# A change to a kernel

A Trainium2 kernel in raw Bass. Each change is traced through the code before it is run; then its result is given, and at the end why.

## The inputs

From the reference program:

~~~python
D_MODEL = 2048
BATCH = 1
SEQ = 256
DEPTH = 1
HEAD_DIM = 64
ATTN_WIDTH = D_MODEL // 2
N_Q_HEADS = ATTN_WIDTH // HEAD_DIM
N_KV_HEADS = N_Q_HEADS // 4
GQA_GROUP = N_Q_HEADS // N_KV_HEADS
N_BRANCH = 3
CMP_LEN = 32
CMP_STRIDE = 16
CMP_OVERLAP = CMP_LEN // CMP_STRIDE
SLC_LEN = 64
SLC_TOPK = 16
WINDOW = 512
Q_BLOCK = 64
CONV_CHANNELS = D_MODEL - ATTN_WIDTH
CONV_TAPS = 31
D_MIX = ATTN_WIDTH + CONV_CHANNELS
D_FF = ((8 * D_MODEL // 3 + 255) // 256) * 256
FFN_CONV_TAPS = 3
N_BUCKETS = 32
MAX_DISTANCE = 128
NORM_EPS = 1e-6
NEG_INF = -1e30
Q_COLS = ATTN_WIDTH
KV_COLS = N_BRANCH * 2 * N_KV_HEADS * HEAD_DIM
GATE_COLS = N_BRANCH * N_Q_HEADS
CONV_IN_COLS = 2 * CONV_CHANNELS
IN_COLS = Q_COLS + KV_COLS + GATE_COLS + CONV_IN_COLS
MLA_HEADS = 8
MLA_Q_RANK = 512
MLA_KV_RANK = 256
MLA_NOPE_DIM = 128
MLA_ROPE_DIM = 64
MLA_QK_DIM = MLA_NOPE_DIM + MLA_ROPE_DIM
MLA_V_DIM = 128
MLA_WIDTH = MLA_HEADS * MLA_V_DIM
ROPE_THETA = 10000.0
Q_BLOCK_2 = 128
def setup_inputs(seed=0):
    out = dict(first_inputs(seed))
    for name, value in second_inputs(seed + 1).items():
        if name != "x":
            out[name + "_2"] = value
    return out
def setup_inputs(seed=0):
    import zlib
    import numpy as np
    out = dict(_drawn_inputs(seed))
    spreads = {}
    factors = {'mix_norm_g': 4.098,
     'conv_b': 4.257,
     'conv_ln_g': 4.16,
     'conv_ln_b': 8.0,
     'ffn_norm_g': 3.388,
     'ffn_conv_b': 6.464,
     'b_ada_2': 2.714,
     'g_pre_mix_2': 3.229,
     'g_post_mix_2': 5.002,
     'g_q_2': 8.0,
     'g_kv_2': 8.0,
     'g_gla_2': 18.528,
     'g_pre_ffn_2': 4.539,
     'g_post_ffn_2': 21.602}
    for name, (base, spread) in spreads.items():
        noise = np.random.default_rng([zlib.crc32(name.encode()), seed]).standard_normal(out[name].shape)
        drawn = base * np.exp(spread * noise) if base else spread * noise
        out[name] = __import__('jax').numpy.asarray(drawn.astype(out[name].dtype))
    for name, factor in factors.items():
        out[name] = (out[name] * factor).astype(out[name].dtype)
    return out
~~~

## The kernel

This version passes the check below. Parts that the changes do not touch are left out, as marked.

~~~python
import concourse.bass as bass
from concourse import mybir
from contextlib import ExitStack
import numpy as np
F32 = mybir.dt.float32
F32R = mybir.dt.float32r
I32 = mybir.dt.int32
ALU = mybir.AluOpType
ACT = mybir.ActivationFunctionType
AX = mybir.AxisListType
P = 128
T = 256
TT = T // P
D = 2048
KD = D // P
HALF = 1024
HEADS, KV_HEADS, GQA, DH = 16, 4, 4, 64
CMP_LEN, CMP_STRIDE = 32, 16
# ... lines 19 to 21 left out
CONV_TAPS, CONV_CH = 31, 1024
CONV_TILES = CONV_CH // P
DFF = 5632
FF_TILES = DFF // P
FF_HALF = FF_TILES // 2
# ... lines 27 to 39 left out
def q_columns():
    cols = []
    for pair in range(KV_HEADS // 2):
# ... lines 43 to 50 left out
MIX_ORDER = [*range(KD // 2, KD), *range(KD // 2)]
class Plan:
    def __init__(self):
# ... lines 54 to 59 stand in the diff
        self.keep = 0
        self.on_pool = set()
# ... lines 62 to 68 left out
    def put_ada(self):
        v, half, kt = self.ada.pop(0)
        self.new_chunk("ada")
        self.chunks[-1].append(("w_ada", kt, v * D + half * HALF, HALF))
    def piece(self, mat, kt, col, n):
        used = sum(x[3] for x in self.chunks[-1]) if self.open else CHUNK
        if used + n > CHUNK:
            self.due += self.rate
            while self.due >= 1 and len(self.ada) > self.keep:
                self.put_ada()
                self.due -= 1
            if len(self.ada) == self.keep:
                self.due = 0.0
            self.new_chunk("split")
            self.pool_due += self.pool_rate
            if self.pool_due >= 1:
                self.pool_due -= 1
                self.on_pool.add(len(self.chunks) - 1)
            used = 0
        self.chunks[-1].append((mat, kt, col, n))
# ... lines 89 to 94 stand in the diff
            self.new_chunk("raw")
            self.chunks[-1].append((mat, 0, c * CHUNK, CHUNK))
            self.groups[key].append(len(self.chunks) - 1)
    def ada_until(self, left, rate):
        self.keep, self.rate = left, rate
    def finish_ada(self):
        while len(self.ada) > self.keep:
            self.put_ada()
def make_plan():
    p = Plan()
# ... lines 105 to 111 stand in the diff
        for j in range(2):
            p.project(("cmp", s, j), "w_in", kv + 256 * s + P * j, P)
    p.raw("cmp_w1", "cmp_w1", 2 * CMP_LEN * DH // CHUNK)
    for j in range(8):
        p.project(("query", j), "w_in", P * j, P)
    p.project("gates", "w_in", gates, N_BRANCH * HEADS)
    for br in (1, 2):
        for j in range(2):
            p.project(("key", br, j), "w_in", kv + 512 * br + P * j, P)
    p.project("value", "w_in_v", 0, 512)
    for n in range(4):
        p.project(("out_conv", n), "w_out", 512 * n, 512, KD // 2, KD // 2)
    p.ada_until(2 * KD, 0.58)
# ... lines 125 to 131 stand in the diff
            p.project(("down1", half, n), "w_down", 512 * n, 512, FF_HALF * half, FF_HALF)
    p.finish_ada()
    p.project("c_q", "w_in_2", 0, Q_RANK)
    p.project("c_kv", "w_in_2_kv", 0, KV_RANK + ROPE + GATE_RANK)
# ... lines 136 to 158 left out
    for half in range(2):
        for g, col, n in FF_GROUPS[half]:
# ... lines 161 to 191 left out
class Stream:
    def __init__(self, plan):
        self.plan = plan
# ... lines 195 to 210 left out
        self.done, self.used, self.ends, self.final = {}, {}, set(), {}
        n = 0
        for key, pieces in plan.groups.items():
            if plan.kinds[pieces[0] if key == "cmp_w1" else pieces[0][0]] != "split":
                continue
            for at, (i, _, _) in enumerate(pieces):
                left[i] -= 1
                if left[i] == 0 or at == len(pieces) - 1:
                    n += 1
                    self.ends.add((key, at))
                    if left[i] == 0:
# ... lines 222 to 227 stand in the diff
                after = next((s for s in self.splits if s >= i + PART_SLOTS), None)
                self.sums.append((i, after))
# ... lines 230 to 232 left out
    def wait_ge(self, sem, value):
        if value > self.most.get(id(sem), 0):
            self.most[id(sem)] = value
            self.e.wait_ge(sem, value)
def two_blocks(nc, WEIGHTS, X, PARAMS, PARAMS1, PARAMS2, POSITIONS, OUT):
    plan = make_plan()
# ... lines 239 to 241 left out
    kinds, groups, final, done_at = plan.kinds, plan.groups, stream.final, stream.done
    c_first = groups["c_q"][0][0]
    gate_first = groups["gate", 0][0][0]
    ada_first = groups["mla_v", 1][-1][0] + 1
    ctx = ExitStack()
    with ctx:
# ... lines 248 to 261 left out
        def place(name, region, offset, shape, dt=F32):
            return nc.alloc_sbuf_tensor_at(name, shape, dt, offset=at[region] + offset)
# ... lines 264 to 266 left out
        h_hi = place("h_hi", "h", 0, [P, KD, T], F32R)
        h_lo = place("h_lo", "h", KD * T * 4, [P, KD, T], F32R)
# ... lines 269 to 281 left out
        def param(name):
            a, b = LASTING[name]
            return lasting[:, a:b]
# ... lines 285 to 290 left out
        def ada(v):
            a = LASTING["b_ada"][0] + v * KD
            return lasting[:, a:a + KD]
# ... lines 294 to 301 left out
        mix_squares, mix_factors = stats(TT), stats(TT)
        square_parts = [stats(TT * 4) for _ in range(6)]
        square_totals = [stats(TT) for _ in range(6)]
        norm_factors = [stats(TT) for _ in range(6)]
        NORM_OUT1, NORM_FINAL, NORM_MIX2, NORM_O2, NORM_FFN2, NORM_F2 = range(6)
# ... lines 307 to 315 left out
        FR = "free"
        bias = place("bias", "wide", 0, [P, HEADS, T])
# ... lines 318 to 335 left out
        conv_y = place("conv_y", "acc", 0, [P, CONV_TILES, T])
        sig = place("sig", "mid", (KD + KD // 2) * T * 4 + 2048, [P, 2, T])
        ln_mean = place("ln_mean", FR, 16640, [P, T])
        ln_rs = place("ln_rs", FR, 16640 + 1024, [P, T])
# ... lines 340 to 346 stand in the diff
        c_q = place("c_q", "acc", 0, [P, TT, Q_RANK])
        c_kv = place("c_kv", "acc", TT * Q_RANK * 4, [P, TT, KV_RANK + ROPE + GATE_RANK])
        small_junk = place("small_junk", FR, 4096, [P, Q_RANK])
        rope_w = place("rope_w", FR, 6144, [P, 8, TT, ROPE2])
# ... lines 351 to 353 left out
        KQ, KKV = Q_RANK // P, KV_RANK // P
# ... lines 355 to 376 left out
        m_scores = place("m_scores", FR, 8192, [P, 3, T])
        m_T = place("m_T", FR, 8192 + 3072, [P, 2, TT, P])
        m_units = [(h, tt) for h in range(MLA_HEADS) for tt in range(TT)]
# ... lines 380 to 385 stand in the diff
        raw_landed = [sem(f"raw_landed{i}") for i in range(RAW_SLOTS)]
        x_landed = [sem(f"x_landed{tt}") for tt in range(TT)]
# ... lines 388 to 394 left out
        scaled, turned, h_shifted, h_rounded, h_ready = sem("scaled"), sem("turned"), sem("h_shifted"), sem("h_rounded"), sem("h_ready")
# ... lines 396 to 405 left out
        pads_ready, conv_a_ready, conv_g_ready, conv_in, taps_done = sem("pads_ready"), sem("conv_a_ready"), sem("conv_g_ready"), sem("conv_in"), sem("taps_done")
# ... lines 407 to 410 left out
        ffn_a_opened, ffn_a_conv, ffn_g_opened, ffn_g_conv = sem("ffn_a_opened"), sem("ffn_a_conv"), sem("ffn_g_opened"), sem("ffn_g_conv")
# ... lines 412 to 442 left out
        UNITS_BEFORE = 4
# ... lines 444 to 446 left out
        def out_steps(u):
            first = max(u - UNITS_BEFORE, 0)
# ... lines 449 to 456 left out
        def tensor_program(e):
# ... lines 458 to 471 left out
                    sums[0] += 1
                    free[6] = ada_ready, sums[0]
# ... lines 474 to 480 stand in the diff
                    k = kt - k0
                    w.wait_ge(*rest_of(i))
                    need(k)
                    if at_piece == 0:
# ... lines 485 to 492 stand in the diff
                            t_hi, t_lo = a_hi[:, k, o * P:(o + 1) * P], a_lo[:, k, o * P:(o + 1) * P]
                            trio = ((t_hi, hi), (t_hi, lo), (t_lo, hi))
                        for q, (s, m) in enumerate(trio):
                            t = e.matmul(out, s, m, start=opens and first and q == 0, stop=closes and last and q == 2)
                    if (key, at_piece) in stream.ends:
                        t.then_inc(multiplied, 1)
                        if stream.used.get(i) is not None and stream.plan.chunks[i][-1][3] + off == widths[i]:
                            reduce_after(i)
                            if not last:
                                yield
            def whole(steps):
                for _ in steps:
                    pass
            tiles = {"turn": 0, "of": (4, 5, 2, 3)}
            def tile_steps(key, a_hi, a_lo, need, n=P):
                b = tiles["of"][tiles["turn"] % len(tiles["of"])]
                tiles["turn"] += 1
                bank_of[key] = b
                yield from project(key, n, [b], [banks[b][0:n, 0:T]], a_hi, a_lo, need, True)
            def tile(key, a_hi, a_lo, need, free_at, n=P):
                whole(tile_steps(key, a_hi, a_lo, need, n))
                free[bank_of[key]] = free_at
            def group_steps(key, n, pair, a_hi, a_lo, need, opens=True, closes=True):
                bank_of[key] = pair
# ... lines 517 to 533 stand in the diff
                    w.wait_ge(diag_ready, first + q + 1)
# ... lines 535 to 547 stand in the diff
                for j in range(2):
                    tile(("cmp", s, j), h_hi, h_lo, need, (tokens_ready, 2 * (2 * s + j) + 2))
            w2 = param1("cmp_w2").rearrange("p (s e) -> p s e", s=2)
            per = CHUNK // DH
            for s in range(2):
                w.wait_ge(tokens_ready, 4 * (s + 1))
                fill(6)
                for l in range(CMP_LEN):
# ... lines 556 to 558 left out
                    first = half * CMP_STRIDE + within
# ... lines 560 to 596 left out
            tile(("key", 1, 0), h_hi, h_lo, need, (keys_ready, 1))
# ... lines 598 to 603 left out
                tile(("key", br, j), h_hi, h_lo, need, (keys_ready, at_key + 2))
# ... lines 605 to 690 left out
            tiles["of"], tiles["turn"] = (4, 5, 2, 3), 0
            for n in range(4):
# ... lines 693 to 702 stand in the diff
                for n in range(4):
                    if half and n == 3:
                        rows(0, (0, 1, 2))
                    pair = (2 * (n % 2), 2 * (n % 2) + 1)
                    group(("down1", half, n), 512, pair, ff_hi, ff_lo, ff_need)
                    at_residual = 16 + 8 * half + 2 * n
                    free[pair[0]], free[pair[1]] = (residual, at_residual + 1), (residual, at_residual + 2)
            rows(0, (3,))
# ... lines 711 to 718 stand in the diff
            free[2], free[3] = (c_kv_copied, 1), (c_kv_copied, 2)
            for h in range(GLA_HEADS):
                tile(("gla_q", h), h_hi, h_lo, need, (gla_q_ready, h + 1))
# ... lines 722 to 758 left out
            for at_group, key in enumerate((("gla_v", 0), ("gla_v", 1), ("gla_r", 0), ("gla_r", 1))):
                pair = (2 * (at_group % 2), 2 * (at_group % 2) + 1)
# ... lines 761 to 766 left out
                free[pair[0]], free[pair[1]] = (sem_of, 2 * key[1] + 1), (sem_of, 2 * key[1] + 2)
# ... lines 768 to 882 left out
            mix2_need = lambda k: w.wait_ge(mla_ready, 2 * k + 2) if k < KD // 2 else w.wait_ge(gla_ready, k - KD // 2 + 1)
            for n in range(4):
                if n == 3:
                    rows(4, (0, 1, 2))
                pair = (2 * (n % 2), 2 * (n % 2) + 1)
                group(("out2", n), 512, pair, mix_hi, mix_lo, mix2_need)
                free[pair[0]], free[pair[1]] = (o_copied, 2 * n + 1), (o_copied, 2 * n + 2)
            rows(4, (3,))
# ... lines 891 to 898 stand in the diff
                    fill(b)
                    for at_tile in range(2):
                        col = (2 * (pair - ff_pairs(g)[0]) + at_tile) * P
# ... lines 902 to 906 left out
            for half in range(2):
# ... lines 908 to 917 left out
                for n in range(4):
                    if half and n == 3:
                        rows(8, (0, 1, 2))
                    pair = (2 * (n % 2), 2 * (n % 2) + 1)
# ... lines 922 to 931 left out
        def scalar_program(e):
# ... lines 933 to 935 left out
            def round_until(last):
                while rounded[0] < len(stream.splits) and stream.splits[rounded[0]] <= last:
                    n = rounded[0]
                    i = stream.splits[n]
                    w.wait_ge(*landed(i))
                    if n >= PART_SLOTS:
                        w.wait_ge(multiplied, stream.used[stream.splits[n - PART_SLOTS]])
                    e.activation(w_hi[:, n % PART_SLOTS, 0:widths[i]], raw[:, i % RAW_SLOTS, 0:widths[i]], ACT.Copy).then_inc(hi_ready, 1)
                    rounded[0] += 1
# ... lines 945 to 949 left out
            def square(norm, n, tt, src):
                count = 2 + 8 * norm + 2 * n + tt
                w.wait_ge(row_squares, count)
                e.activation(junk[:, :], src, ACT.Square, accum_out=square_parts[norm][:, tt * 4 + n:tt * 4 + n + 1]).then_inc(row_squares, 1)
# ... lines 954 to 970 stand in the diff
                w.wait_ge(x_landed[tt], 16)
                e.activation(wide[:, tt, :], x[:, tt, :], ACT.Square, accum_out=mix_squares[:, tt:tt + 1]).then_inc(row_squares, 1)
            round_h(0, param("mix_norm_g"))
            for j in range(CONV_TILES):
                out = made(("conv_a", j))
                w.wait_ge(pads_ready, CONV_TILES)
                e.activation(conv_u[:, j, PAD:PAD + T], out[:, 0:T], ACT.Copy).then_inc(conv_a_ready, 1)
# ... lines 978 to 980 left out
                e.activation(sig[:, j % 2, :], out[:, 0:T], ACT.Sigmoid).then_inc(conv_g_ready, 1)
# ... lines 982 to 987 left out
            for j in range(8):
                out = made(("query", j))
                e.activation(queries[:, j, :], out[:, 0:T], ACT.Copy, scale=DH ** -0.5).then_inc(queries_ready, 1)
# ... lines 991 to 993 left out
            e.activation(keys[:, 0, 0, :], out[:, 0:T], ACT.Copy).then_inc(keys_ready, 1)
            for tt in range(TT):
                w.wait_ge(gates_turned, tt + 1)
                e.activation(gates[:, tt, :, :].rearrange("p h b -> p (h b)"), banks[2 + tt][:, 0:NG], ACT.Copy).then_inc(gates_ready, 1)
# ... lines 998 to 1000 left out
            for br, j in ((1, 1), (2, 0), (2, 1)):
                out = made(("key", br, j))
                e.activation(keys[:, br - 1, j, :], out[:, 0:T], ACT.Copy).then_inc(keys_ready, 1)
            w.wait_ge(ln_summed, 1)
            w.wait_ge(cmp_ready, 1)
            e.activation(ln_mean[:, :], banks[7][:, 0:T], ACT.Copy, scale=1.0 / CONV_CH).then_inc(ln_mean_ready, 1)
# ... lines 1007 to 1014 left out
            for j in range(CONV_TILES):
                w.wait_ge(ln_scaled, j + 1)
                e.activation(conv_y[:, j, :], conv_y[:, j, :], ACT.Silu, scale=ln_g[:, j:j + 1], bias=ln_b[:, j:j + 1]).then_inc(swished, 1)
                if j == CONV_TILES // 2:
                    round_until(value_chunk(VALUE_STEPS[0] + 2) + AHEAD)
            for j in range(CONV_TILES):
                w.wait_ge(swished, j + 1)
                e.activation(mix_hi[:, KD // 2 + j, :], conv_y[:, j, :], ACT.Copy).then_inc(conv_rounded, 1)
                if j == CONV_TILES // 2:
                    round_until(value_chunk(VALUE_STEPS[0] + 3) + AHEAD)
            outs = made("value")
            w.wait_ge(rows_written, 16)
            for tt in range(TT):
                e.activation(values[:, tt, :, :].rearrange("p b c -> p (b c)"), outs[tt][:, :], ACT.Copy).then_inc(values_ready, 1)
            def unit_exp(u):
# ... lines 1030 to 1032 left out
                for br in range(2):
                    e.activation(s[:, br, :], s[:, br, :], ACT.Exp, bias=m[:, br:br + 1], accum_out=row_sum[:, 2 * u + br:2 * u + br + 1]).then_inc(exped, 1)
            def unit_weights(u):
# ... lines 1036 to 1039 left out
                e.activation(s, s, ACT.Copy, scale=coef[:, 2 * u + 1:2 * u + 2]).then_inc(win_weighted, 1)
            def unit_transpose(u):
# ... lines 1042 to 1044 left out
                e.activation(cmp_T[:, :], banks[6][0:NCMP, 0:P], ACT.Copy).then_inc(cmp_T_ready, 1)
# ... lines 1046 to 1078 left out
            for half in range(2):
                first = FF_HALF * half
# ... lines 1081 to 1107 left out
            outs = made("c_q")
# ... lines 1109 to 1111 left out
            outs = made("c_kv")
# ... lines 1113 to 1135 left out
            for k in range(KQ + KKV):
                w.wait_ge(latent_turned, k + 1)
                dst = cq_hi[:, k, :] if k < KQ else ckv_hi[:, k - KQ, :]
                gain = param("g_q")[:, k:k + 1] if k < KQ else param("g_kv")[:, k - KQ:k - KQ + 1]
# ... lines 1140 to 1164 left out
            for at_group, key in enumerate((("gla_v", 0), ("gla_v", 1), ("gla_r", 0), ("gla_r", 1))):
# ... lines 1166 to 1173 left out
                outs = made(key)
# ... lines 1175 to 1217 left out
            for n in range(2):
                outs = made(("mla_v", n))
# ... lines 1220 to 1249 left out
            for n in range(4):
                outs = made(("out2", n))
# ... lines 1252 to 1269 left out
            for half in range(2):
                for g, col, n in FF_GROUPS[half]:
                    if g % 6:
                        ff_round(g - 1, groups["gate", g][0][0])
                    outs = made(("gate", g))
                    if g:
                        w.wait_ge(ff_turned, ff_pairs(g - 1)[-1] + 1)
                    for tt in range(TT):
                        e.activation(product[:, tt, 0:n], outs[tt][:, 0:n], ACT.Silu).then_inc(ffn_silu, 1)
                    round_until(final["up", g] + AHEAD)
                ff_round(6 * half + 5, groups["down2", half, 0][0][0])
                for n in range(4):
                    if half == 0:
                        outs = made(("down2", 0, n))
                        for tt in range(TT):
                            e.activation(wide[:, tt, n * 512:(n + 1) * 512], outs[tt][:, :], ACT.Copy).then_inc(o_copied, 1)
# ... lines 1286 to 1290 left out
        def vector_program(e):
# ... lines 1292 to 1308 left out
            def sum_ada(i):
                _, kt, col, _ = plan.chunks[i][0]
                count = stream.ada_no[i]
# ... lines 1312 to 1315 left out
                if kt == 0:
                    if m >= 2:
                        w.wait_ge(ada_reduced, m - 1)
                    if m in (0, 1):
                        w.wait_ge(conv_ready, CONV_TILES)
# ... lines 1321 to 1326 left out
                else:
                    w.wait_ge(ada_summed, count - 1)
                    e.scalar_tensor_tensor(acc, src, s, acc, ALU.mult, ALU.add).then_inc(ada_summed, 1)
            def rests_until(last):
                while at_chunk[0] <= min(last, len(widths) - 1):
                    i = at_chunk[0]
                    at_chunk[0] += 1
                    if kinds[i] == "ada":
                        sum_ada(i)
                    elif kinds[i] == "split":
                        n = stream.split_no[i]
                        while sums[0] < len(stream.sums) and stream.sums[sums[0]][1] is not None and n >= PART_SLOTS + 1 and \
                                stream.sums[sums[0]][1] <= stream.splits[n - PART_SLOTS - 1]:
                            add_ada()
                        if i not in plan.on_pool:
                            slot = n % PART_SLOTS
                            w.wait_ge(hi_ready, n + 1)
                            e.tensor_tensor(w_lo[:, slot, 0:widths[i]], raw[:, i % RAW_SLOTS, 0:widths[i]], w_hi[:, slot, 0:widths[i]].bitcast(F32), ALU.subtract).then_inc(rests_dve, 1)
            def made(key):
                rests_until(final[key] + AHEAD)
                w.wait_ge(multiplied, done_at[key])
                b = bank_of[key]
                return [banks[q] for q in b] if isinstance(b, tuple) else banks[b]
            def add_squares(norm):
# ... lines 1351 to 1369 stand in the diff
                        w.wait_ge(h_shifted, 16 * (stage - 2) + k + 1)
                        t = chain(e.tensor_copy(h_hi[:, k, :], tmp))
                        w.wait_ge(dve_step, t)
                    e.tensor_tensor(h_lo[:, k, :], tmp, h_hi[:, k, :].bitcast(F32), ALU.subtract).then_inc(h_ready, 1)
            def diagonals(first, vec, quarters):
                for q in quarters:
                    if q >= 2:
                        w.wait_ge(row_made, first + q - 1)
                    for k in range(4):
                        t = e.tensor_scalar(diag[:, q % 2, k * P:(k + 1) * P], identity, vec[:, 4 * q + k:4 * q + k + 1], None, ALU.mult)
                    t.then_inc(diag_ready, 1)
# ... lines 1381 to 1388 stand in the diff
            for j in range(CONV_TILES):
                e.memset(conv_u[:, j, 0:PAD], 0.0).then_inc(pads_ready, 1)
            kcmp_zero = chain(e.memset(kcmp[:, :, :, :], 0.0))
            conv_w = param1("conv_w").rearrange("p (j t) -> p j t", j=CONV_TILES)
# ... lines 1393 to 1421 left out
            for j in range(CONV_TILES):
                rests_and_taps(final["conv_a", j] + AHEAD, 5)
                rests_and_taps(final["conv_g", j] + AHEAD, 5)
                u = conv_u[:, j, PAD:PAD + T]
                w.wait_ge(conv_a_ready, j + 1)
                w.wait_ge(conv_g_ready, j + 1)
# ... lines 1428 to 1448 left out
            rests_and_taps(final["key", 1, 0] + AHEAD, 5)
# ... lines 1450 to 1459 left out
            e.tensor_tensor(cmp_p[:, HEADS:NU, :], cmp_scores[:, HEADS:NU, :], bias[:, :, END::CMP_STRIDE], ALU.add).then_inc(cmp_taken, 1)
# ... lines 1461 to 1463 left out
            e.tensor_tensor(cmp_p[:, :, :], cmp_p[:, :, :], cmp_max.unsqueeze(2).to_broadcast([P, NU, NCMP]), ALU.subtract).then_inc(cmp_shifted, 1)
# ... lines 1465 to 1476 left out
            rests_and_taps(final["key", 2, 1] + AHEAD, 5)
# ... lines 1478 to 1480 left out
            for j in range(CONV_TILES):
                w.wait_ge(taps_done, j + 1)
                e.tensor_tensor(conv_y[:, j, :], conv_y[:, j, :], ln_mean[:, :], ALU.subtract).then_inc(centred, 1)
# ... lines 1484 to 1486 left out
            w.wait_ge(centred, CONV_TILES)
            e.tensor_scalar(v, banks[7][:, 0:T], 1.0 / CONV_CH, EPS, ALU.mult, ALU.add).then_inc(ln_var_ready, 1)
# ... lines 1489 to 1502 left out
            for j in range(CONV_TILES):
                k = KD // 2 + j
                w.wait_ge(conv_rounded, j + 1)
                e.tensor_tensor(mix_lo[:, k, :], conv_y[:, j, :], mix_hi[:, k, :].bitcast(F32), ALU.subtract).then_inc(conv_ready, 1)
# ... lines 1507 to 1531 left out
            def unit_output(u):
                h, tt = divmod(u, TT)
                r, cols = slice(DH * (h % 2), DH * (h % 2) + DH), slice(tt * P, (tt + 1) * P)
                w.wait_ge(attn_rounded, u + 1)
                e.tensor_tensor(mix_lo[r, h // 2, cols], banks[(2, 7)[u % 2]][r, 0:P], mix_hi[r, h // 2, cols].bitcast(F32), ALU.subtract).then_inc(attn_ready, 1)
            def residual_group(key, n, dst_of):
                outs = made(key)
                for tt in range(TT):
                    dst = dst_of[:, tt, n * 512:(n + 1) * 512]
                    e.tensor_tensor(dst, outs[tt][:, :], dst, ALU.add).then_inc(residual, 1)
            for u in range(NU + 3):
# ... lines 1543 to 1548 left out
                for at_step in out_steps(u):
                    if at_step < len(OUT_STEPS):
                        rests_until(out_step_chunk(at_step) + AHEAD)
                        n, chunk_of_n = OUT_STEPS[at_step]
                        if chunk_of_n == 3:
                            residual_group(("out_conv", n), n, x)
# ... lines 1555 to 1562 stand in the diff
                w.wait_ge(dve_step, t)
                e.scalar_tensor_tensor(y[:, 2:T], out[:, 0:T - 2], ff_w[:, j, 0:1], y[:, 2:T], ALU.mult, ALU.add).then_inc(done_sem, 1)
            def ffn_product_of(j):
                s = j % 2
                w.wait_ge(ffn_silu, j + 1)
                w.wait_ge(ffn_a_conv, j + 1)
                e.tensor_tensor(ffn_a[:, s, :], ffn_a[:, s, :], ffn_g[:, s, :], ALU.mult).then_inc(ffn_product, 1)
            def ffn_rest(j):
                jj = j % FF_HALF
                w.wait_ge(ff_rounded, j + 1)
                e.tensor_tensor(ff_lo[:, jj, :], ffn_a[:, j % 2, :], ff_hi[:, jj, :].bitcast(F32), ALU.subtract).then_inc(ff_ready, 1)
            for half in range(2):
                first = FF_HALF * half
# ... lines 1576 to 1596 left out
            for q in range(4):
                for tt in range(TT):
# ... lines 1599 to 1601 left out
                    e.scalar_tensor_tensor(x_q, x_q, norm_factors[NORM_FINAL][:, tt:tt + 1], banks[ROW_BANKS[q]][:, :], ALU.mult, ALU.mult).then_inc(x_normed, 1)
            def fold(gain, v):
                e.scalar_tensor_tensor(ada(v), ada(v), 1.0, param(gain), ALU.add, ALU.mult).then_inc(folded, 1)
            def fold_gate(gain, v):
                e.tensor_tensor(ada(v), ada(v), param(gain), ALU.mult).then_inc(folded, 1)
            w.wait_ge(ada_ready, 6)
# ... lines 1608 to 1615 stand in the diff
                w.wait_ge(latent_factors, tt + 1)
                e.tensor_scalar(c_q[:, tt, :], c_q[:, tt, :], q_factors[:, tt:tt + 1], None, ALU.mult).then_inc(c_q_scaled, 1)
# ... lines 1618 to 1634 left out
            for bits in (7, 8, 8, 24):
                m, ex = np.frexp(rest)
                piece = float(np.ldexp(np.round(m * 2 ** bits), int(ex) - bits))
# ... lines 1638 to 1651 left out
            for k in range(KQ + KKV):
                w.wait_ge(latent_rounded, k + 1)
                gain = param("g_q")[:, k:k + 1] if k < KQ else param("g_kv")[:, k - KQ:k - KQ + 1]
                hi, lo = (cq_hi[:, k, :], cq_lo[:, k, :]) if k < KQ else (ckv_hi[:, k - KQ, :], ckv_lo[:, k - KQ, :])
                e.scalar_tensor_tensor(lo, banks[6 + k % 2][:, 0:T], gain, hi.bitcast(F32), ALU.mult, ALU.subtract).then_inc(latent_ready, 1)
# ... lines 1657 to 1768 left out
            outs = made("q_rope")
# ... lines 1770 to 1804 left out
            def latent_output(u):
# ... lines 1806 to 1808 left out
                e.tensor_tensor(mix_lo[:, h, toks], banks[5][:, 0:P], mix_hi[:, h, toks].bitcast(F32), ALU.subtract).then_inc(mla_ready, 1)
# ... lines 1810 to 1820 left out
            def gated_residual(norm, first):
                for q in range(4):
                    for tt in range(TT):
                        w_q, x_q = wide[:, tt, q * 512:(q + 1) * 512], x[:, tt, q * 512:(q + 1) * 512]
                        w.wait_ge(row_factors, 2 * (norm + 1) + tt + 1)
                        w.wait_ge(row_made, first + q + 1)
                        e.scalar_tensor_tensor(w_q, w_q, norm_factors[norm][:, tt:tt + 1], banks[ROW_BANKS[q]][:, :], ALU.mult, ALU.mult).then_inc(row_taken, 1)
                        w.wait_ge(row_taken, (first - 4) * 2 + 2 * q + tt + 1)
# ... lines 1829 to 1838 left out
            add_ada_before(gate_first)
            add_squares(NORM_O2)
            gated_residual(NORM_O2, 4)
            w.wait_ge(ada_ready, 10)
# ... lines 1843 to 1850 stand in the diff
                    w.wait_ge(ff_rounded, FF_TILES + pair + 1)
                    jj = 2 * (pair % 11)
                    hi, lo = (which[:, jj:jj + 2, :].rearrange("p a t -> p (a t)") for which in (ff_hi, ff_lo))
                    e.tensor_tensor(lo, banks[6 + pair % 2][:, :], hi.bitcast(F32), ALU.subtract).then_inc(ff_ready, 1)
            for half in range(2):
                for g, col, n in FF_GROUPS[half]:
# ... lines 1857 to 1859 left out
                    outs = made(("up", g))
                    for tt in range(TT):
                        w.wait_ge(ffn_silu, FF_TILES + 2 * g + tt + 1)
                        e.tensor_tensor(product[:, tt, 0:n], outs[tt][:, 0:n], product[:, tt, 0:n], ALU.mult).then_inc(ffn_product, 1)
# ... lines 1864 to 1880 left out
        def gpsimd_program(e):
# ... lines 1882 to 1885 left out
            def rests_until(last):
                while taken[0] < len(on_pool) and on_pool[taken[0]] <= last:
                    i = on_pool[taken[0]]
                    n = stream.split_no[i]
                    slot = n % PART_SLOTS
                    w.wait_ge(hi_ready, n + 1)
                    e.tensor_tensor(w_lo[:, slot, 0:widths[i]], raw[:, i % RAW_SLOTS, 0:widths[i]], w_hi[:, slot, 0:widths[i]].bitcast(F32), ALU.subtract).then_inc(rests_pool, 1)
                    taken[0] += 1
# ... lines 1894 to 1911 left out
            w.wait_ge(h_ready, 16)
            e.dma_start(bias[:, :, :], along).then_inc(bias_landed, 16)
# ... lines 1914 to 1986 left out
def layout(i):
# ... lines 1988 to 1993 left out
    w_in = i["w_in"][0]
# ... lines 1995 to 2004 left out
    plan = make_plan()
# ... lines 2006 to 2011 left out
        for mat, kt, col, n in chunk:
# ... lines 2013 to 2066 left out
~~~

## The check

Each version is built for the chip and then run in the instruction-level simulator with its race detector on. The run must end, and the outputs must be finite and agree with the reference within bounds. A version can fail by a data race, a semaphore race, a deadlock, NaN or inf, wrong values, a read of memory that it has not written, or a refusal by the build. The simulator fills memory that was never written with NaN and refuses most reads of bytes that still belong to an earlier tile.

## Change 1, to the kernel above

~~~diff
--- before.py
+++ after.py
@@ -54,6 +54,7 @@
         self.chunks = []
         self.kinds = []
         self.groups = {}
+        self.pairs = {}
         self.ada = [(v, half, kt) for v in range(6) for half in range(2) for kt in range(KD)]
         self.rate = 0.0
         self.due = 0.0
@@ -89,6 +90,9 @@
         return len(self.chunks) - 1, used, kt
     def project(self, key, mat, col, n, k0=0, nk=KD, order=None):
         self.groups[key] = [self.piece(mat, kt, col, n) for kt in order or range(k0, k0 + nk)]
+    def project_pair(self, key, first, second, mat, cols, n):
+        self.groups[key] = [self.piece(mat, kt, col, n) for kt in range(KD) for col in cols]
+        self.pairs[first] = self.pairs[second] = key
     def raw(self, key, mat, pieces):
         self.groups[key] = []
         for c in range(pieces):
@@ -105,7 +109,8 @@
     kv = HEADS * DH
     gates = kv + N_BRANCH * 512
     conv = gates + N_BRANCH * HEADS
-    for j in range(CONV_TILES):
+    p.project_pair("conv_first", ("conv_a", 0), ("conv_g", 0), "w_in", (conv, conv + CONV_CH), P)
+    for j in range(1, CONV_TILES):
         p.project(("conv_a", j), "w_in", conv + P * j, P)
         p.project(("conv_g", j), "w_in", conv + CONV_CH + P * j, P)
     for s in range(2):
@@ -125,7 +130,9 @@
     for n in range(4):
         p.project(("out_attn", n), "w_out", 512 * n, 512, 0, KD // 2)
     for half in range(2):
-        for j in range(FF_HALF * half, FF_HALF * (half + 1)):
+        if half == 0:
+            p.project_pair("up_first", ("up_a", 0), ("up_g", 0), "w_up", (0, DFF), P)
+        for j in range(FF_HALF * half or 1, FF_HALF * (half + 1)):
             p.project(("up_a", j), "w_up", P * j, P)
             p.project(("up_g", j), "w_up", DFF + P * j, P)
         for n in range(4):
@@ -222,6 +229,8 @@
                         self.used[i] = n
             self.done[key] = n
             self.final[key] = pieces[-1][0]
+        for key, pair in plan.pairs.items():
+            self.done[key], self.final[key] = self.done[pair], self.final[pair]
         self.sums = []
         for i, kind in enumerate(plan.kinds):
             if kind == "ada" and plan.chunks[i][0][1] == KD - 1:
@@ -340,7 +349,7 @@
         ln_q = place("ln_q", FR, 8960, [P, T])
         ln_sq = place("ln_sq", "mid", (KD // 2) * T * 4, [P, CONV_TILES, T])
         junk = place("junk", FR, 10240, [P, 512])
-        work2 = place("work2", FR, 0, [P, 2, T])
+        work2 = place("work2", FR, 0, [P, 4, T])
         ffn_a = place("ffn_a", FR, 2048, [P, 2, T])
         ffn_g = place("ffn_g", FR, 4096, [P, 2, T])
         diag = place("diag", FR, 6144, [P, 2, 512])
@@ -380,6 +389,7 @@
         product = place("product", FR, 2048, [P, TT, 512])
         banks = [ctx.enter_context(nc.psum_tensor(f"bank{b}", [P, 512], F32)) for b in range(8)]
         bank_of = {}
+        TURN_BANKS = ((6, 7, 0, 1), (6, 7, 0, 1), (6, 7, 4, 5), (6, 7, 4, 5))
         ROW_BANKS = (4, 5, 7, 0)
         def sem(name):
             return ctx.enter_context(nc.semaphore(name))
@@ -474,7 +484,7 @@
             def reduce_after(i):
                 while sums[0] < len(stream.sums) and stream.sums[sums[0]][1] is not None and stream.sums[sums[0]][1] <= i:
                     reduce_ada(stream.sums[sums[0]][0] + 1)
-            def project(key, n, out_banks, outs, a_hi, a_lo, need, tile, opens=True, closes=True):
+            def project(key, n, out_banks, outs, a_hi, a_lo, need, tile, opens=True, closes=True, by_turns=False):
                 pieces = groups[key]
                 k0 = min(kt for _, _, kt in pieces)
                 for at_piece, (i, off, kt) in enumerate(pieces):
@@ -485,8 +495,11 @@
                         for b in out_banks:
                             fill(b)
                     hi, lo = part(i, w_hi, off, n), part(i, w_lo, off, n)
-                    first, last = at_piece == 0, at_piece == len(pieces) - 1
+                    span = len(outs) if by_turns else 1
+                    first, last = at_piece < span, at_piece >= len(pieces) - span
                     for o, out in enumerate(outs):
+                        if by_turns and o != at_piece % span:
+                            continue
                         if tile:
                             trio = ((hi, a_hi[:, k, :]), (hi, a_lo[:, k, :]), (lo, a_hi[:, k, :]))
                         else:
@@ -517,17 +530,31 @@
                 yield from project(key, n, pair, [banks[b][:, 0:n] for b in pair], a_hi, a_lo, need, False, opens, closes)
             def group(key, n, pair, a_hi, a_lo, need, opens=True, closes=True):
                 whole(group_steps(key, n, pair, a_hi, a_lo, need, opens, closes))
-            def turn_h(stage, freed):
+            def turn_steps(stage, freed):
                 for k in range(KD):
-                    b = 6 + k % 2
+                    b = TURN_BANKS[stage][k % 4]
                     for tt in range(TT):
                         w.wait_ge(scaled, 8 * stage + 2 * (k // 4) + tt + 1)
                         fill(b)
                         t = e.transpose(banks[b][:, tt * P:(tt + 1) * P], wide[:, tt, k * P:(k + 1) * P], identity)
                     t.then_inc(turned, 1)
                     free[b] = freed(k)
-            def h_need(stage):
-                return lambda k: w.wait_ge(h_ready, 16 * stage + k + 1)
+                    yield
+            def h_need(stage, freed):
+                turning = turn_steps(stage, freed)
+                done = [0]
+                def need(k):
+                    while done[0] < min(k + 4, KD):
+                        next(turning)
+                        done[0] += 1
+                    w.wait_ge(h_ready, 16 * stage + k + 1)
+                return need
+            def tile_pair(key, first, second, a_hi, a_lo, need, free_first, free_second):
+                both = (4, 5)
+                tiles["turn"] += 2
+                bank_of[first], bank_of[second] = both
+                whole(project(key, P, both, [banks[b][:, 0:T] for b in both], a_hi, a_lo, need, True, by_turns=True))
+                free[4], free[5] = free_first, free_second
             def rows(first, quarters):
                 for q in quarters:
                     b = ROW_BANKS[q]
@@ -535,13 +562,13 @@
                     fill(b)
                     e.matmul(banks[b][:, :], ones, diag[:, q % 2, :], start=True, stop=True).then_inc(row_made, 1)
             w.wait_ge(params_landed, 16)
-            turn_h(0, lambda k: (h_ready, k + 1))
             w.wait_ge(params1_landed, 16)
             K1 = BUCKETS + 1
             e.matmul(banks[0][0:HEADS, 0:ROW], param1("rel_bias")[0:K1, :], param1("one_hot")[0:K1, :], start=True, stop=True).then_inc(table_made, 1)
             free[0] = table_ready, 1
-            need = h_need(0)
-            for j in range(CONV_TILES):
+            need = h_need(0, lambda k: (h_ready, k + 1))
+            tile_pair("conv_first", ("conv_a", 0), ("conv_g", 0), h_hi, h_lo, need, (conv_a_ready, 1), (conv_g_ready, 1))
+            for j in range(1, CONV_TILES):
                 tile(("conv_a", j), h_hi, h_lo, need, (conv_a_ready, j + 1))
                 tile(("conv_g", j), h_hi, h_lo, need, (conv_g_ready, j + 1))
             for s in range(2):
@@ -693,10 +720,10 @@
                 pair = (2 * (n % 2), 2 * (n % 2) + 1)
                 group(("out_attn", n), 512, pair, mix_hi, mix_lo, attn_need)
                 free[pair[0]], free[pair[1]] = (residual, 8 + 2 * n + 1), (residual, 8 + 2 * n + 2)
-            turn_h(1, lambda k: (h_ready, 16 + k + 1))
-            need = h_need(1)
+            need = h_need(1, lambda k: (h_ready, 16 + k + 1))
+            tile_pair("up_first", ("up_a", 0), ("up_g", 0), h_hi, h_lo, need, (ffn_a_conv, 1), (ffn_g_conv, 1))
             for half in range(2):
-                for j in range(FF_HALF * half, FF_HALF * (half + 1)):
+                for j in range(FF_HALF * half or 1, FF_HALF * (half + 1)):
                     tile(("up_a", j), h_hi, h_lo, need, (ffn_a_conv, j + 1))
                     tile(("up_g", j), h_hi, h_lo, need, (ffn_g_conv, j + 1))
                 ff_need = lambda k, half=half: w.wait_ge(ff_ready, FF_HALF * half + k + 1)
@@ -711,8 +738,7 @@
             for q in range(4):
                 free[ROW_BANKS[q]] = x_normed, 2 * q + 2
             reduce_ada(c_first)
-            turn_h(2, lambda k: (h_shifted, k + 1))
-            need = h_need(2)
+            need = h_need(2, lambda k: (h_shifted, k + 1))
             group("c_q", Q_RANK, (0, 1), h_hi, h_lo, need)
             free[0], free[1] = (c_q_copied, 1), (c_q_copied, 2)
             group("c_kv", KV_RANK + ROPE + GATE_RANK, (2, 3), h_hi, h_lo, need)
@@ -891,8 +917,7 @@
             for q in range(4):
                 free[ROW_BANKS[q]] = row_taken, 2 * q + 2
             reduce_ada(gate_first)
-            turn_h(3, lambda k: (h_shifted, 16 + k + 1))
-            need = h_need(3)
+            need = h_need(3, lambda k: (h_shifted, 16 + k + 1))
             def turn_product(g):
                 for pair in ff_pairs(g):
                     b = 6 + pair % 2
@@ -954,17 +979,17 @@
             def round_h(stage, gain):
                 for k in range(KD):
                     w.wait_ge(turned, 16 * stage + k + 1)
-                    e.activation(h_hi[:, k, :], banks[6 + k % 2][:, 0:T], ACT.Copy, scale=gain[:, k:k + 1]).then_inc(h_rounded, 1)
+                    e.activation(h_hi[:, k, :], banks[TURN_BANKS[stage][k % 4]][:, 0:T], ACT.Copy, scale=gain[:, k:k + 1]).then_inc(h_rounded, 1)
             def shift_h(stage, scale_v, shift_v):
                 for k in range(KD):
                     w.wait_ge(turned, 16 * stage + k + 1)
-                    if k >= 2:
-                        w.wait_ge(h_ready, 16 * stage + k - 1)
+                    if k >= 4:
+                        w.wait_ge(h_ready, 16 * stage + k - 3)
                     count = 16 * (stage - 2) + k + 1
-                    e.activation(work2[:, k % 2, :], banks[6 + k % 2][:, 0:T], ACT.Identity, scale=ada(scale_v)[:, k:k + 1], bias=ada(shift_v)[:, k:k + 1]).then_inc(h_shifted, 1)
+                    e.activation(work2[:, k % 4, :], banks[TURN_BANKS[stage][k % 4]][:, 0:T], ACT.Identity, scale=ada(scale_v)[:, k:k + 1], bias=ada(shift_v)[:, k:k + 1]).then_inc(h_shifted, 1)
                     if k % 2:
                         w.wait_ge(h_shifted, count)
-                        e.activation(h_hi[:, k, :], work2[:, 1, :], ACT.Copy).then_inc(h_rounded, 1)
+                        e.activation(h_hi[:, k, :], work2[:, k % 4, :], ACT.Copy).then_inc(h_rounded, 1)
             w.wait_ge(params_landed, 16)
             e.activation(silu_c, param("c"), ACT.Silu).then_inc(silu_c_ready, 1)
             for tt in range(TT):
@@ -1351,19 +1376,25 @@
                 for tt in range(TT):
                     w.wait_ge(row_squares, 2 + 8 * norm + 7 + tt)
                     e.tensor_reduce(square_totals[norm][:, tt:tt + 1], square_parts[norm][:, tt * 4:tt * 4 + 4], AX.X, ALU.add).then_inc(square_sums, 1)
-            def scale_h(factors, count):
-                for n in range(4):
+            def scale_h(factors, count, quarters):
+                for n in quarters:
                     for tt in range(TT):
                         cols = slice(n * 512, (n + 1) * 512)
                         w.wait_ge(row_factors, count + tt + 1)
                         e.tensor_scalar(wide[:, tt, cols], x[:, tt, cols], factors[:, tt:tt + 1], None, ALU.mult).then_inc(scaled, 1)
-            def rest_h(stage, gain):
+            def rest_h(stage, gain, factors, count):
+                scale_h(factors, count, (0, 1))
                 for k in range(KD):
+                    if k in (2, 6):
+                        scale_h(factors, count, (2 + k // 4,))
                     w.wait_ge(h_rounded, 16 * stage + k + 1)
-                    e.scalar_tensor_tensor(h_lo[:, k, :], banks[6 + k % 2][:, 0:T], gain[:, k:k + 1], h_hi[:, k, :].bitcast(F32), ALU.mult, ALU.subtract).then_inc(h_ready, 1)
-            def shift_h(stage):
+                    e.scalar_tensor_tensor(h_lo[:, k, :], banks[TURN_BANKS[stage][k % 4]][:, 0:T], gain[:, k:k + 1], h_hi[:, k, :].bitcast(F32), ALU.mult, ALU.subtract).then_inc(h_ready, 1)
+            def shift_h(stage, factors, count):
+                scale_h(factors, count, (0, 1))
                 for k in range(KD):
-                    tmp = work2[:, k % 2, :]
+                    if k in (2, 6):
+                        scale_h(factors, count, (2 + k // 4,))
+                    tmp = work2[:, k % 4, :]
                     if k % 2:
                         w.wait_ge(h_rounded, 32 + 8 * (stage - 2) + k // 2 + 1)
                     else:
@@ -1381,8 +1412,7 @@
             w.wait_ge(params_landed, 16)
             for tt in range(TT):
                 w.wait_ge(x_landed[tt], 16)
-            scale_h(mix_factors, 0)
-            rest_h(0, param("mix_norm_g"))
+            rest_h(0, param("mix_norm_g"), mix_factors, 0)
             w.wait_ge(table_made, 1)
             e.tensor_copy(table[:, :], banks[0][0:HEADS, 0:ROW]).then_inc(table_ready, 1)
             w.wait_ge(params1_landed, 16)
@@ -1555,8 +1585,7 @@
             for n in range(4):
                 residual_group(("out_attn", n), n, x)
             add_squares(NORM_OUT1)
-            scale_h(norm_factors[NORM_OUT1], 2)
-            rest_h(1, param("ffn_norm_g"))
+            rest_h(1, param("ffn_norm_g"), norm_factors[NORM_OUT1], 2)
             ff_w = param("ffn_conv_w").rearrange("p (j t) -> p j t", t=3)
             def conv3(out, y, j, done_sem):
                 t = chain(e.scalar_tensor_tensor(y[:, 1:T], out[:, 0:T - 1], ff_w[:, j, 1:2], y[:, 1:T], ALU.mult, ALU.add))
@@ -1608,8 +1637,7 @@
             fold("g_pre_mix", 1)
             fold_gate("g_post_mix", 2)
             add_squares(NORM_MIX2)
-            scale_h(norm_factors[NORM_MIX2], 6)
-            shift_h(2)
+            shift_h(2, norm_factors[NORM_MIX2], 6)
             rests_until(final["c_q"] + AHEAD)
             rests_until(final["c_kv"] + AHEAD)
             for tt in range(TT):
@@ -1843,8 +1871,7 @@
             fold("g_pre_ffn", 4)
             add_squares(NORM_FFN2)
             w.wait_ge(x_gated, 8)
-            scale_h(norm_factors[NORM_FFN2], 2 * (NORM_FFN2 + 1))
-            shift_h(3)
+            shift_h(3, norm_factors[NORM_FFN2], 2 * (NORM_FFN2 + 1))
             def ff_rest(g, first_chunk):
                 rests_until(first_chunk + AHEAD)
                 for pair in ff_pairs(g):
~~~

### Trace

1. The diff, in order.
- `Plan`: `pairs` and `project_pair` interleave two column sets per `kt`. `conv_first` replaces conv_a 0 and conv_g 0; `up_first` replaces up_a 0 and up_g 0.
- `Stream`: `done` and `final` are copied to the pair's member names.
- `work2` grows from [P,2,T] to [P,4,T], that is FR bytes 0 to 4096.
- `TURN_BANKS` gives four banks per stage: (6,7,0,1) for stages 0 and 1, (6,7,4,5) for 2 and 3.
- `project` gains `by_turns`. `turn_h` becomes a generator drawn by `need`. `tile_pair` uses banks 4 and 5.
- At the start of the tensor program, the turns move behind the `rel_bias` matmul in bank 0.
- Scalar `round_h` and `shift_h` follow the new banks and four `work2` slots.
- Vector `scale_h` takes quarters, interleaved in `rest_h` and `shift_h`.

2. `project_pair` order. `for kt in range(KD) for col in cols` gives 32 pieces: 0 is (kt 0, a), 1 is (kt 0, g), ..., 31 is (kt 15, g). With `span` 2, output `o` takes pieces where `o == at_piece % 2`. First is `at_piece < 2`, so pieces 0 and 1 open banks 4 and 5. Last is `at_piece >= 30`, closing both. The separate banks 4 and 5 also keep one group's start flag from clearing the other's written bits, since the Trainium skill's PSUM page limits the clear to one 2 KiB bank. The accumulation closes correctly.

3. `fill(b)` for the outputs runs at `at_piece == 0` over both `out_banks`. `tiles["turn"] += 2` skips exactly the entries 4 and 5, so the next tiles use 2 and 3. `bank_of` is set for both members when tracing the tensor program, and `made` reads it with `done_at` from the pair. This closes.

4. `scale_h` quarters. Before the loop, quarters 0 and 1 raise `scaled` to 4. The turn for k waits for `8*stage + 2*(k//4) + tt + 1`: k 0 to 3 need 2, k 4 to 7 need 4, k 8 to 11 need 6. Quarter 2 is issued at k = 2 and quarter 3 at k = 6. For `need(5)` the tensor side runs turn 8, which needs quarter 2. Vector reaches k = 2 once h_ready for k 0 and 1 is issued, which requires turns 0 and 1 only. `need(9)` draws turn 12, and vector issues quarter 3 after h_ready 6. In itself this handshake moves forward.

5. `work2` slots. At k = 4, scalar waits `h_ready >= 16*stage + 1`, k = 0's finish, before rewriting slot 0. At k = 15 it waits for count 12, k = 11, which held slot 3. On odd k the scalar copies from `work2[:, k % 4, :]`, waiting `h_shifted` first. The slot reuse closes.

6. Does the enlarged `work2` meet `ffn_a` (2048 to 4096) or `product` (2048 to 6144)? The first `ffn_a` use is in stage 1, and its readers precede stage 2's `scaled` on the vector queue, with `ff_ready` waited by down1. `product` is first written after `made(("gate", 0))`, whose matmuls waited for h_ready 64. These two close; other FR tenants stand in lines left out.

7. The first stage and its banks. The tensor program now reads: wait `params_landed`, wait `params1_landed`, `e.matmul(banks[0][0:HEADS, 0:ROW], ...).then_inc(table_made, 1)`, `free[0] = table_ready, 1`. Then `tile_pair("conv_first", ...)` calls `need(0)`.
With `done[0] = 0`, the loop runs while `done[0] < min(4, 16)`, so turns 0, 1, 2 and 3 are all issued before the first product. Their banks are 6, 7, 0, 1.
Turn 2 does `b = TURN_BANKS[0][2]` = 0 and `fill(0)`. The body of `fill` is left out; its use with the `free[b] = (sem, value)` pairs shows that it waits for that pair. So turn 2 waits for `table_ready >= 1`.

8. Who raises `table_ready`? The vector program prints
`rest_h(0, param("mix_norm_g"), mix_factors, 0)`
`w.wait_ge(table_made, 1)`
`e.tensor_copy(table[:, :], banks[0][0:HEADS, 0:ROW]).then_inc(table_ready, 1)`.
The copy stands behind the whole of `rest_h(0)`. Does `rest_h` need turn 2? At k = 0, vector waits `h_rounded >= 1`, met by turn 0. At k = 1, count 2, met by turn 1. At k = 2 it issues quarter 2 and then waits `h_rounded >= 3`. The scalar `round_h` at k = 2 waits `turned >= 3`. The tensor queue raises `turned` to 3 only on turn 2, which is held at `table_ready >= 1`.
The ring is tensor turn 2, vector `table_ready`, vector `rest_h` k = 2, scalar `h_rounded` 3, tensor turn 2. Counts stop at `turned` 2, `h_rounded` 2, `h_ready` 2, `table_ready` 0. Each engine issues its stream in order and no printed line raises `table_ready` elsewhere.

9. Was this ring present before? The old order ran all 16 turns in banks 6 and 7, each freed by `h_ready`, and only afterwards the table matmul. Vector could finish `rest_h(0)` with no look at bank 0. The new bank list and the moved matmul together close the ring.

10. A second place: in `project`, `w.wait_ge(*rest_of(i))` stands before `need(k)`. For the first chunk the rest must thus be made before any turn. Whether vector or the pool makes it, and whether lines left out issue it before `rest_h(0)`, is not printed. If it is vector's work behind `rest_h(0)`, the tensor queue stops even earlier, with `turned` at 0. That would be the same kind of failure.

11. Stage 1 uses banks 0 and 1 as well. Their `free` entries come from out_attn group n = 2: residual counts 8+5 and 8+6. Vector issues those sums before `rest_h(1)`, so that stage has no table ring. Stages 2 and 3 use 4 and 5, freed by `x_normed` and `row_taken`, issued earlier on vector as well.

12. Weighing. Piece order, slots and scaling counts hold. The ring of steps 7 and 8 is met in the first microseconds of work, on every schedule, ahead of any possible overlap in FR or any value error. The forecast is a hang.

Verdict before the run: it deadlocks (chance of passing: 3 in 100).

### Result

The version deadlocked.

~~~text
DeadlockException: Deadlock detected!
simulate(): machine quiescent with 29 timeline(s) still parked — deadlock:
  core 0 I-136: parked on SemWait { wait: SyncWait { sync_type: semaphore, id: 117, ant_name: Some("rests_dve"), wait_mode: sem_ge_imm, wait_value: Some(1), wait_reg: None }, receive_overhead_ns: 12 }
  core 0 I-14942: parked on SemWait { wait: SyncWait { sync_type: semaphore, id: 133, ant_name: Some("turned"), wait_mode: sem_ge_imm, wait_value: Some(1), wait_reg: None }, receive_overhead_ns: 8 }
  core 0 I-18584: parked on SemWait { wait: SyncWait { sync_type: semaphore, id: 135, ant_name: Some("h_rounded"), wait_mode: sem_ge_imm, wait_value: Some(1), wait_reg: None }, receive_overhead_ns: 7 }
[cut]
~~~

## Trying a fix

Step 10 named this stop: `rests_dve` 1, `turned` 1 and `h_rounded` 1 stay unmet. Step 8's `table_ready` ring lies behind it. Repair: `round_until` and `rests_until` inside each stage's loop, the table in bank 2, and chunks 0 to 3 kept off a likely late pool.

~~~diff
--- before.py
+++ after.py
@@ -83,5 +83,5 @@
             self.new_chunk("split")
             self.pool_due += self.pool_rate
-            if self.pool_due >= 1:
+            if self.pool_due >= 1 and len(self.chunks) > 4:
                 self.pool_due -= 1
                 self.on_pool.add(len(self.chunks) - 1)
@@ -391,4 +391,7 @@
         bank_of = {}
         TURN_BANKS = ((6, 7, 0, 1), (6, 7, 0, 1), (6, 7, 4, 5), (6, 7, 4, 5))
+        TURN_KEYS = ("conv_first", "up_first", "c_q", ("gate", 0))
+        def turn_chunk(stage, k):
+            return max(i for i, _, kt in groups[TURN_KEYS[stage]] if kt == k)
         ROW_BANKS = (4, 5, 7, 0)
         def sem(name):
@@ -565,6 +568,6 @@
             w.wait_ge(params1_landed, 16)
             K1 = BUCKETS + 1
-            e.matmul(banks[0][0:HEADS, 0:ROW], param1("rel_bias")[0:K1, :], param1("one_hot")[0:K1, :], start=True, stop=True).then_inc(table_made, 1)
-            free[0] = table_ready, 1
+            e.matmul(banks[2][0:HEADS, 0:ROW], param1("rel_bias")[0:K1, :], param1("one_hot")[0:K1, :], start=True, stop=True).then_inc(table_made, 1)
+            free[2] = table_ready, 1
             need = h_need(0, lambda k: (h_ready, k + 1))
             tile_pair("conv_first", ("conv_a", 0), ("conv_g", 0), h_hi, h_lo, need, (conv_a_ready, 1), (conv_g_ready, 1))
@@ -979,8 +982,10 @@
             def round_h(stage, gain):
                 for k in range(KD):
+                    round_until(turn_chunk(stage, k))
                     w.wait_ge(turned, 16 * stage + k + 1)
                     e.activation(h_hi[:, k, :], banks[TURN_BANKS[stage][k % 4]][:, 0:T], ACT.Copy, scale=gain[:, k:k + 1]).then_inc(h_rounded, 1)
             def shift_h(stage, scale_v, shift_v):
                 for k in range(KD):
+                    round_until(turn_chunk(stage, k))
                     w.wait_ge(turned, 16 * stage + k + 1)
                     if k >= 4:
@@ -1386,4 +1391,5 @@
                 scale_h(factors, count, (0, 1))
                 for k in range(KD):
+                    rests_until(turn_chunk(stage, k))
                     if k in (2, 6):
                         scale_h(factors, count, (2 + k // 4,))
@@ -1393,4 +1399,5 @@
                 scale_h(factors, count, (0, 1))
                 for k in range(KD):
+                    rests_until(turn_chunk(stage, k))
                     if k in (2, 6):
                         scale_h(factors, count, (2 + k // 4,))
@@ -1415,5 +1422,5 @@
             rest_h(0, param("mix_norm_g"), mix_factors, 0)
             w.wait_ge(table_made, 1)
-            e.tensor_copy(table[:, :], banks[0][0:HEADS, 0:ROW]).then_inc(table_ready, 1)
+            e.tensor_copy(table[:, :], banks[2][0:HEADS, 0:ROW]).then_inc(table_ready, 1)
             w.wait_ge(params1_landed, 16)
             for j in range(CONV_TILES):
~~~

The weight parts for `kt` k are now made at loop index k, before the turns that only later products draw, and bank 2 is not refilled until `conv_a` 1, so both rings open. A rounding waits only for products of earlier chunks. Risks are the pool's left-out order in later stages, another tenant under the larger `work2`, and an ada reduction in bank 6 during `up_first`. A pass is somewhat likelier than not. Chance of passing: 62 in 100.

The patched version passed the check.

The pass confirms that the interleaved roundings and rests and the table in bank 2 together remove the deadlock; it was not run on a chip. The patch cures the fault. "A rounding waits only for products of earlier chunks" is false: `round_until` also waits for `landed(i)`. The guard on chunks 0 to 3 guesses at left-out pool lines. No hunk ran alone.

## Why change 1 failed

On in-order queues, a wait must not stand ahead of the work that leads to its own increment. Here `w.wait_ge(*rest_of(i))` precedes `need(k)`, so the tensor queue waits for `rests_dve` 1 before turn 0. The vector queue has that rest behind `rest_h(0)`, which waits for `h_rounded` 1, and the scalar queue waits for `turned` 1, which only turn 0 raises. Before the change, `turn_h(0, ...)` issued all 16 turns before any `project`, so `rest_h(0)` could finish first. A chip would hang too, by the same waits; the Trainium skill's hang page lists unsatisfiable semaphore waits as a cause.

The trace in hindsight. The outcome was right, but the cause ranked first was not the one reported. Step 10 names the real ring and left it open on lines not printed; the message settles it.

Step 8 is false in "Counts stop at `turned` 2, `h_rounded` 2, `h_ready` 2": the parked waits want 1, so `turned` and `h_rounded` stood at 0, and `h_ready` had no increment. Step 12 is false in "The ring of steps 7 and 8 is met in the first microseconds of work, on every schedule": the tensor queue stopped before turn 0.

The bank 0 ring of steps 7 and 8 follows from the code once the first is removed, resting on the left-out body of `fill`; no run showed it alone. The patched version lacks it, since the table matmul and its copy use bank 2, which no turn uses.

To carry over. When work that ran before a loop is moved into a callback inside it, check every wait that stands before the callback: its increment must not lie, on another engine's in-order queue, behind a consumer of moved work that the callback has yet to issue.
